# A change to a kernel

A Trainium2 kernel in raw Bass. Each change is traced through the code before it is run; then its result is given, and at the end why.

## The inputs

From the reference program:

~~~python
D_MODEL = 1024
BATCH = 1
SEQ = 256
DEPTH = 2
N_MEM = 256
A_HEADS = 4
A_QK_DIM = 64
A_V_DIM = 2 * A_QK_DIM
A_QK_COLS = A_HEADS * 2 * A_QK_DIM
A_WIDTH = A_HEADS * A_V_DIM
POOL_WINDOWS = (2, 4, 8, 16)
POOL_GROUPS = len(POOL_WINDOWS)
POOL_GROUP_DIM = (D_MODEL // 2) // POOL_GROUPS
POOL_WIDTH = POOL_GROUPS * POOL_GROUP_DIM
EVEN_IN = 2 * A_QK_COLS + A_WIDTH + POOL_WIDTH
EVEN_MIX = A_WIDTH + POOL_WIDTH
CONV_WIDTH = 3
CONV_DIM = D_MODEL
X_HEADS = 4
X_HEAD_DIM = D_MODEL // X_HEADS
D_FF = 4 * D_MODEL
REL_BUCKETS = 32
REL_MAX_EXACT = REL_BUCKETS // 2
REL_MAX_DIST = 128
Q_BLOCK = 128
N_EVEN = (DEPTH + 1) // 2
N_ODD = DEPTH // 2
EPS = 1e-6
DEPTH_2 = 1
FOX_HEADS = 8
FOX_HEAD_DIM = 64
FOX_WIDTH = FOX_HEADS * FOX_HEAD_DIM
RET_HEADS = 4
RET_HEAD_DIM = 128
RET_WIDTH = RET_HEADS * RET_HEAD_DIM
MIX_WIDTH = FOX_WIDTH + RET_WIDTH
D_FF_2 = 4 * D_MODEL
RET_CHUNK = 128
ROPE_BASE = 10000.0
N_MOD = 6
IN_COLS = 4 * FOX_WIDTH + FOX_HEADS + 4 * RET_WIDTH
def setup_inputs(seed=0):
    out = dict(first_inputs(seed))
    for name, value in second_inputs(seed + 1).items():
        if name != "x":
            out[name + "_2"] = value
    return out
def setup_inputs(seed=0):
    import zlib
    import numpy as np
    out = dict(_drawn_inputs(seed))
    spreads = {}
    factors = {'mem_norm_g': 8.0,
     'norm_xattn_g': 8.0,
     'final_norm_g': 2.728,
     'lambda_q1': 8.0,
     'subln_g': 4.621,
     'q_norm_gain_2': 8.0,
     'k_norm_gain_2': 8.0,
     'fox_out_gain_2': 30.102,
     'ret_out_gain_2': 27.244}
    for name, (base, spread) in spreads.items():
        noise = np.random.default_rng([zlib.crc32(name.encode()), seed]).standard_normal(out[name].shape)
        drawn = base * np.exp(spread * noise) if base else spread * noise
        out[name] = __import__('jax').numpy.asarray(drawn.astype(out[name].dtype))
    for name, factor in factors.items():
        out[name] = (out[name] * factor).astype(out[name].dtype)
    return out
~~~

## The kernel

This version passes the check below. Parts that the changes do not touch are left out, as marked.

~~~python
from contextlib import ExitStack
import math
import numpy as np
import concourse.bass as bass
from concourse import mybir
F32 = mybir.dt.float32
F32R = mybir.dt.float32r
BF16 = mybir.dt.bfloat16
ALU = mybir.AluOpType
ACT = mybir.ActivationFunctionType
AX_X = mybir.AxisListType.X
P = 128
D = 1024
S = 256
T = S // P
KC = D // P
NB = 512
HC = KC // 2
HALF = HC * NB
RING = 4
# ... lines 21 to 64 left out
UNIT = {}
# ... lines 66 to 68 left out
    UNIT[_name] = len(UNITS)
# ... lines 70 to 75 left out
ORDER = []
# ... lines 77 to 84 left out
POS = {half: p for p, half in enumerate(ORDER)}
# ... lines 86 to 90 left out
class Signal:
    def __init__(self, sem, labels):
        self.sem = sem
# ... lines 94 to 96 left out
    def at(self, label):
        return self.sem, self.value[label]
    def up(self, label):
        assert self.order[self.raised] == label, (self.order[self.raised], label)
        self.raised += 1
        return self.sem, 1
def constants():
# ... lines 104 to 126 left out
    decay = np.where(diff[:, None, :] >= 0,
# ... lines 128 to 141 left out
def program(nc, ctx, d, out):
    def sb(name, shape, dt=F32):
        return ctx.enter_context(nc.sbuf_tensor(name, shape, dt))
    def sem(name):
        return ctx.enter_context(nc.semaphore(name))
    def signal(name, labels):
        return Signal(sem(name), labels)
    raw = sb("raw", [P, RING, HC, NB])
    hi = sb("hi", [P, RING, HC, NB], F32R)
    lo = sb("lo", [P, RING, HC, NB], F32R)
    xt = sb("xt", [P, KC, 2, S], F32R)
    xt_hi, xt_lo = xt[:, :, 0, :], xt[:, :, 1, :]
    yt_hi = sb("yt_hi", [P, KC, S], F32R)
    yt_lo = sb("yt_lo", [P, KC, S], F32R)
    with nc.sbuf_tensor("mt", [P, KC, 2, S], F32R) as mt:
        mt_hi, mt_lo = mt[:, :, 0, :], mt[:, :, 1, :]
    late = sb("late", [P, 4096])
# ... lines 159 to 162 left out
    ident = sb("ident", [P, P])
# ... lines 164 to 175 left out
    lam = sb("lam", [P, 8])
# ... lines 177 to 181 left out
    gain_col, q_scale = sb("gain_col", [P, KC]), sb("q_scale", [P, T])
    ps = ctx.enter_context(nc.psum_tensor("ps", [P, 8, NB], F32))
# ... lines 184 to 191 left out
    def cut(ap, a):
        return ap.rearrange("p (a b) -> p a b", a=a)
# ... lines 194 to 199 left out
    kv_k, kv_v = w(5120, KC, S), w(7168, T, D)
# ... lines 201 to 203 left out
    gain, gain_rows = w(9216, D), w(9216, P)[0:KC]
    pool_t, a_t = w(10240, 4, S), w(10240, 2, 4, P)
    bucket_m, rel, bias_row = w(10368, 384), w(10752, 4), w(10756, 384)
    diff_o, diff_sq = w(0, 4, S), w(1024, 4, S)
    cq_t, p_t = w(0, KC, S), w(2048, 2, 4, P)
# ... lines 209 to 217 left out
    k_aug, q_aug = late[:, 0:1040], late[:, 1040:2080]
    k_aug = k_aug.rearrange("p (t a b) -> p t a b", t=T, a=8)
    q_aug = q_aug.rearrange("p (t a b) -> p t a b", t=T, a=8)
    head_sq = late[:, 2080:3104].rearrange("p (a b) -> p a b", a=2)
# ... lines 222 to 224 left out
    lf_z, lf_a = late[:, 3104:3360], late[:, 3360:3616]
    lf_nat, cum_junk = late[:, 3616:3632], late[:, 3632:3648]
    mean_sq, tot_sq = late[:, 3648:3712], late[:, 3712:3728]
    head_r, ff_raw = late[:, 3728:3792], late[:, 3792:3856]
    mod_t = (w(3200, P)[0:24], late[0:24, 3856:3984])
    e0, e1a, e1b = cut(hn[:, 0, :], 8), cut(hn[:, 1, :], 4), late[:, 0:1024].rearrange("p (a b) -> p a b", a=4)
    e_t0, e_t1 = w(8192, 8, P), late[:, 1040:3088].rearrange("p (a b) -> p a b", a=16)
    fo_nat, ro_nat = w(9216, T, NB), w(8192, T, NB)
    rq_nat, rk_nat = w(6144, T, NB), w(0, T, NB)
    rq_t, rk_t, rv_nat = w(5120, 4, S), w(6144, 4, S), w(7168, T, NB)
    ret_p, decay_m = w(2048, 4, S + P), w(1024, 4, S)
    gate_m_row, scale_f_row, shift_f_row, gate_f_row = w(0, D), w(10240, D), w(4096, D), w(7168, D)
    gated = w(5120, 2 * T, NB)
    mod_dram = nc.dram_tensor("mod_rows", (48, P), F32, kind="Internal").ap()
    def mod_row(n):
        return bass.AP(tensor=mod_dram.tensor, offset=n * D, ap=[[0, P], [1, D]])
# ... lines 241 to 253 stand in the diff
    bias_stored, out_stored = sem("bias_stored"), sem("out_stored")
    stat_tiles = [(n, t) for n in STATS for t in range(T)]
    norm_tiles = [(n, t) for n in NORMS for t in range(T)]
    EARLY = [("mix0", t) for t in range(T)] + [("mem", t) for t in range(T)]
    SQ_ORDER = []
    for _n in STATS:
        if _n not in ("final", "mix2"):
            SQ_ORDER += [(_n, t, b) for t in range(T) for b in range(2)]
    ROOT_ORDER = [(n, t) for n, t, b in SQ_ORDER if b == 1]
    squares = signal("squares_summed", SQ_ORDER)
    mean_done = signal("mean_done", [x for x in ROOT_ORDER if x[0] != "mlp2"])
# ... lines 265 to 271 stand in the diff
    set_up = sem("constants_set")
    bias_masked = signal("bias_masked", [0, 1])
    pool_y_ready = signal("pool_y_ready", [0, 1])
    YT = [("pool", 0), ("pool", 1), ("diff", 0), ("diff", 1), ("conv", 0), ("conv", 1)]
    yt_ready = signal("yt_ready", YT)
    yt_hi_ready = signal("yt_hi_ready", YT[0:4] + [("x0", hd) for hd in range(4)] + YT[4:6]
                         + [("x1", hd) for hd in range(4)]
# ... lines 279 to 281 left out
    GROUPS = [(name, g) for name in ("d", "x0", "x1") for g in range(4)]
# ... lines 283 to 305 left out
    mod_turned, mod_stored = signal("mod_turned", [0, 1]), sem("mod_stored")
# ... lines 307 to 334 left out
    fill_count = [0] * 8
    def fill(label):
        return fills[label][1]
    def read(label):
        n, _, k = fills[label]
        return freed[n], k
    def free(label):
# ... lines 342 to 349 stand in the diff
    for _u in range(NU):
        name = NAME[_u]
        if (name in ("q0", "q1")
                or (name == "conv" and (_u - UNIT["conv"]) % 3 == 0)
                or (name in ("mlp0", "mlp1", "mlp2") and (_u - UNIT[name]) % 4 < 2
                    and (int(name[3]), (_u - UNIT[name]) // 4, (_u - UNIT[name]) % 4) not in BY_TILE)):
            MERGED.append(_u)
# ... lines 357 to 361 left out
    def _(pe):
        XT, YT_, MT = (xt_hi, xt_lo, xt), (yt_hi, yt_lo), (mt_hi, mt_lo, mt)
        def claim(n, label):
            if claims[n]:
                pe.wait_ge(freed[n], claims[n])
            claims[n] += 1
            fills[label] = (n, None, claims[n])
            return ps[:, n, :]
        def filled_by(mm, label):
            n, _, k = fills[label]
            fill_count[n] += 1
            fills[label] = (n, (filled[n], fill_count[n]), k)
            mm.then_inc(filled[n], 1)
        def used(mm, u, b, label=None):
            p = POS[(u, b)]
            mm.then_inc(half_used, 1)
            if label is not None:
                n, _, k = fills[label]
                fills[label] = (n, (half_used, p + 1), k)
        def need(u, b):
            pe.wait_ge(lo_ready, split_count(POS[(u, b)]))
# ... lines 383 to 385 left out
        def unit_w(u, x, banks, waits=((), ()), hooks={}):
            for b in range(2):
                slot = POS[(u, b)] % RING
                for j in range(4):
# ... lines 390 to 394 left out
                    if b == 0 and j % 2 == 0:
                        claim(banks[j // 2], ("u", u, j // 2))
                    o = ps[:, banks[j // 2], (j % 2) * S:(j % 2 + 1) * S]
                    for k in range(HC):
                        c = b * HC + k
                        for n, (xs, ws) in enumerate(((x[0], hi), (x[0], lo), (x[1], hi))):
                            mm = pe.matmul(o, ws[:, slot, k, j * P:(j + 1) * P], xs[:, c, :],
                                           start=(c == 0 and n == 0 and j % 2 == 0),
                                           stop=(c == KC - 1 and n == 2), skip_group_check=True)
                    if b == 1 and j == 1:
                        filled_by(mm, ("u", u, 0))
                used(mm, u, b, ("u", u, 1) if b else None)
# ... lines 407 to 428 left out
        def tile_half(u, b, x, t, n, first, last, hooks={}, key=None, lower=None):
            slot = POS[(u, b)] % RING
            for k in range(HC):
                if key + (k,) in hooks:
                    hooks[key + (k,)]()
                c = b * HC + k
                for i, (xs, ws) in enumerate(((x[0], hi), (x[0], lo), (x[1], hi))):
                    if lower is not None and k == 0 and i == 2:
                        pe.wait_ge(*lower)
                    mm = pe.matmul(ps[:, n, :], xs[:, c, t * P:(t + 1) * P], ws[:, slot, k, :],
                                   start=(first and k == 0 and i == 0), stop=(last and k == HC - 1 and i == 2),
                                   skip_group_check=True)
            return mm
# ... lines 442 to 483 left out
        def transposes(n, t):
            pe.wait_ge(*normed.at((n, t)))
            for j in range(2):
                o = claim(turn_bank(t, j), (n, t, j))
                for k in range(HC):
                    c = j * HC + k
                    mm = pe.transpose(o[:, k * P:(k + 1) * P], hn[:, t, c * P:(c + 1) * P], ident[:, :])
                filled_by(mm, (n, t, j))
        def transposes_by_half(n, t):
            for j in range(2):
                pe.wait_ge(*rows_ready.at((n, t, j)))
                o = claim(turn_bank(t, j), (n, t, j))
                for k in range(HC):
                    c = j * HC + k
                    mm = pe.transpose(o[:, k * P:(k + 1) * P], hn[:, t, c * P:(c + 1) * P], ident[:, :])
                filled_by(mm, (n, t, j))
# ... lines 500 to 507 left out
        def turn_probs(grp, e, heads, tiles, part=0, n=6):
            o = claim(n, ("t", grp, part))
            for i, (a, b) in enumerate([(a, b) for a in heads for b in tiles]):
                mm = pe.transpose(o[:, i * P:(i + 1) * P], e[:, a, b * P:(b + 1) * P], ident[:, :])
            filled_by(mm, ("t", grp, part))
        def head_sums(name, halves, sq):
            pe.wait_ge(set_up, 4)
            pe.wait_ge(*hsq.at(name))
            o = claim(4, ("h", name))
            n = halves.shape[1]
            for t in range(T):
                for c in range(4):
                    mm = pe.matmul(o[:, (4 * t + c) * n:(4 * t + c + 1) * n],
                                   sq[:, c, t * P:(t + 1) * P], halves, start=True, stop=True,
                                   skip_group_check=True)
            filled_by(mm, ("h", name))
        def head_back(name, wide=None):
            pe.wait_ge(*hinverse.at(name))
            for b in range(2):
                o = claim(4 + b, ("b", name, b))
                for c in (2 * b, 2 * b + 1):
                    for t in range(T):
# ... lines 530 to 532 left out
                        mm = pe.matmul(o[:, (c % 2) * S + t * P:(c % 2) * S + (t + 1) * P],
                                       r, ident[:, :], start=True, stop=True, skip_group_check=True)
                filled_by(mm, ("b", name, b))
        def mod_turn(n, b):
            def run():
                pe.wait_ge(*mod_ready.at(n))
                o = claim(b, ("mod", n))
                filled_by(pe.transpose(o[0:24, 0:P], mod[:, 24 * n:24 * n + 24], ident[:, :]), ("mod", n))
# ... lines 541 to 561 stand in the diff
                pe.wait_ge(*rstd_done.at(("mix0", t)))
                c = stat_tiles.index(("mix0", t))
# ... lines 564 to 592 stand in the diff
        evicted(UNIT["l0_u"])
        for g in range(4):
            n = g // 2
            if g % 2 == 0:
                claim(4 + n, ("pool_t", n))
            for t in range(T):
                mm = pe.matmul(ps[:, 4 + n, (g % 2) * S + t * P:(g % 2 + 1) * S], u_nat[:, t, g * P:(g + 1) * P],
                               pool_m[:, t, g, t * P:], start=(t == 0), stop=(t == T - 1), skip_group_check=True)
            if g % 2 == 1:
                filled_by(mm, ("pool_t", n))
        def pooled():
            for g in range(4):
                n = g // 2
                if g % 2 == 0:
                    pe.wait_ge(*read(("pool_t", n)))
                    claim(6 + n, ("pool_y", n))
                mm = pe.matmul(ps[:, 6 + n, (g % 2) * S:(g % 2 + 1) * S], pool_w[:, g, :], pool_t[:, g, :],
                               start=True, stop=True, skip_group_check=True)
                if g % 2 == 1:
                    filled_by(mm, ("pool_y", n))
        unit_x(UNIT["l0_v"], XT, (2, 3),
               hooks={(0, 1): turn("mem")[0], (1, 0): turn("mem")[1], (1, 1): pooled})
        evicted(UNIT["l0_q"])
        evicted(UNIT["l0_k"])
        def diff_scores(g):
            def run():
                hg, qt = g // 2, g % 2
                nk = P * (qt + 1)
                for s in range(2):
                    o = claim(4 + s, ("s", ("d", g), s))
                    r = slice(64 * s, 64 * s + 64)
                    for a in range(2):
                        mm = pe.matmul(o[:, a * S:a * S + nk], q_t[r, 2 * hg + a, qt * P:(qt + 1) * P],
                                       k_t[r, 2 * hg + a, 0:nk], start=True, stop=True, skip_group_check=True)
                    filled_by(mm, ("s", ("d", g), s))
# ... lines 628 to 633 left out
        def diff_values(g):
            def run():
# ... lines 636 to 639 left out
                if qt == 0:
                    claim(7, ("o", ("d", hg)))
                for a in range(2):
                    for kt in range(qt + 1):
                        mm = pe.matmul(ps[:, 7, a * S + qt * P:a * S + (qt + 1) * P],
                                       v_nat[:, kt, (2 * hg + a) * P:(2 * hg + a + 1) * P],
                                       a_t[:, g % 2, a * (qt + 1) + kt, :],
                                       start=(kt == 0), stop=(kt == qt), skip_group_check=True)
# ... lines 648 to 705 left out
        def cross_out(x, more={}):
            uo, waits, hooks, _ = cross(x)
            late = [("o", (x, 2)), ("o", (x, 3))]
# ... lines 709 to 772 left out
        def forget_sums():
            pe.wait_ge(loaded["const2"], 16)
# ... lines 775 to 836 left out
        def fox_values(qt, b):
            def run():
# ... lines 839 to 843 left out
                for hd in range(8):
                    for kt in range(qt + 1):
                        p = e_t0[:, hd, :] if qt == 0 else e_t1[:, 2 * hd + kt, :]
                        mm = pe.matmul(o[:, hd * 64:(hd + 1) * 64], p, fv_nat[:, kt, hd * 64:(hd + 1) * 64],
                                       start=(kt == 0), stop=(kt == qt), skip_group_check=True)
                filled_by(mm, ("no", "fo", qt))
            return run
        def nat_turned(label, ready, src, t, b):
            def run():
                pe.wait_ge(*ready)
                o = claim(b, label)
                for k in range(4):
                    mm = pe.transpose(o[:, k * P:(k + 1) * P], src[:, t, k * P:(k + 1) * P], ident[:, :])
                filled_by(mm, label)
            return run
        unit_x(UNIT["rk"], XT, (0, 1), hooks={(0, 0): together(fox_turned(0, 6), fox_turned(1, 7)),
# ... lines 860 to 863 left out
        unit_x(UNIT["rv"], XT, (2, 3), hooks={(0, 0): fox_turned(5, 6), (0, 1): fox_values(1, 7), (1, 0): mod_turn(1, 6),
                                              (1, 1): together(*rq_turned)})
        def ret_scores(a):
            def run():
# ... lines 868 to 870 left out
                o = claim(4 + a, ("rs", a))
                pe.matmul(o[:, 0:S], rk_t[:, a, 0:P], rq_t[:, a, :], start=True, stop=True, skip_group_check=True)
                filled_by(pe.matmul(o[:, S:S + P], rk_t[:, a, P:S], rq_t[:, a, P:S], start=True, stop=True,
                                    skip_group_check=True), ("rs", a))
            return run
        unit_x(UNIT["fog"], XT, (0, 1), hooks={(0, 1): together(*rk_turned), (1, 0): together(ret_scores(0), ret_scores(1)),
                                               (1, 1): together(ret_scores(2), ret_scores(3))})
        def ret_values(qt, b):
            def run():
                for t in range(qt + 1):
                    pe.wait_ge(*read(("u", UNIT["rv"], t)))
                o = claim(b, ("no", "ro", qt))
                for a in range(4):
                    pe.wait_ge(*decayed.at((a, 1)))
                    for kt in range(qt + 1):
                        p = ret_p[:, a, qt * P:(qt + 1) * P] if kt == 0 else ret_p[:, a, S:S + P]
                        mm = pe.matmul(o[:, a * P:(a + 1) * P], p, rv_nat[:, kt, a * P:(a + 1) * P],
                                       start=(kt == 0), stop=(kt == qt), skip_group_check=True)
                filled_by(mm, ("no", "ro", qt))
# ... lines 890 to 892 left out
        unit_x(UNIT["rg"], XT, (2, 3), hooks={(0, 1): together(ret_values(0, 4), ret_values(1, 5)),
                                              (1, 0): mixed_turned["fo", 0], (1, 1): mixed_turned["fo", 1]})
        def late_heads(t):
            return lambda: pe.wait_ge(*read(("mixed", "ro", t)))
        pair(UNIT["out2"], ((read(("mixed", "fo", 0)), read(("mixed", "fo", 1))), ()),
             {(0, 0, 1): mixed_turned["ro", 0], (0, 1, 0): mixed_turned["ro", 1],
              (1, 0, 0): late_heads(0), (1, 0, 1): late_heads(1),
              (1, 1, 1, 3): lambda: transposes_by_half("mlp2", 0)})
# ... lines 901 to 914 stand in the diff
            if p == 6:
                sp.dma_start(flat(pool_w), d["pool_w"]).then_inc(loaded["pool"], 16)
                sp.dma_start(work[:, 5120:7168], d["pool"]).then_inc(loaded["pool"], 16)
            if p >= RING:
                sp.wait_ge(lo_ready, split_count(p - RING))
            sp.dma_start(raw[:, p % RING], d["weights"][2 * u + b]).then_inc(landed[p % RING], 16)
        last = UNIT["mlp2"] + 14
        for t in range(T):
            for n in range(2):
                sp.wait_ge(*read(("u", last + n, t)))
                blk = slice(n * NB, (n + 1) * NB)
                sp.dma_start(out[t * P:(t + 1) * P, blk], h[:, t, blk]).then_inc(out_stored, 16)
        sp.wait_ge(out_stored, 64)
    @block.scalar
    def _(act):
        steps = [0]
        halves = [0]
        def step(ins):
            steps[0] += 1
            ins.then_inc(act_step, 1)
            act.wait_ge(act_step, steps[0])
        def landings(p):
# ... lines 937 to 951 stand in the diff
            act.wait_ge(landed[p % RING], 16 * landings(p))
            if p >= RING:
                act.wait_ge(half_used, p - RING + 1)
            if ORDER[p][0] - UNIT["out2"] in (0, 1):
                gains = "retg" if ORDER[p][1] else "foxg"
                for k in range(HC):
                    ins = act.activation(hi[:, p % RING, k], raw[:, p % RING, k], ACT.Copy, scale=col(gains, k))
                ins.then_inc(hi_ready, 1)
            elif ORDER[p][0] in QUERIES:
                act.activation(hi[:, p % RING], raw[:, p % RING], ACT.Copy, scale=1.0 / 16).then_inc(hi_ready, 1)
            else:
                act.activation(hi[:, p % RING], raw[:, p % RING], ACT.Copy).then_inc(hi_ready, 1)
        def hi_in_pieces(p, name):
# ... lines 965 to 968 left out
            act.activation(hi[:, p % RING, 0:2], raw[:, p % RING, 0:2], ACT.Copy).then_inc(*hi_piece.up(name))
            act.activation(hi[:, p % RING, 2:4], raw[:, p % RING, 2:4], ACT.Copy).then_inc(hi_ready, 1)
        def refill(u, b):
            if POS[(u, b)] + RING < NH:
                hi_half(POS[(u, b)] + RING)
        def copy0(u, dst, mid=None, scale=None):
# ... lines 975 to 980 left out
            (act.activation(dst, src, ACT.Copy) if scale is None else act.activation(dst, src, ACT.Copy, scale=scale))\
                .then_inc(*free(("u", u, 0)))
            refill(u, 1)
        def low_parts(u, dst, parts=range(2)):
            for n in parts:
# ... lines 986 to 989 left out
                act.activation(dst[:, 2 * n:2 * n + 2, :], ps[:, b0:b0 + 2, S:NB], ACT.Copy)\
# ... lines 991 to 998 left out
        def sum_squares(n, t, b, src):
            c = 2 * stat_tiles.index((n, t)) + b
            junk = late[:, (2 * t + b) * NB:(2 * t + b + 1) * NB] if n == "mlp2" else hn[:, t, b * NB:(b + 1) * NB]
            act.activation(junk, src[:, b * NB:(b + 1) * NB], ACT.Square, scale=1.0 / 32,
# ... lines 1003 to 1007 left out
        def turned_hi_part(n, t, j, dst):
            act.wait_ge(*fill((n, t, j)))
            act.activation(dst[:, j * HC:(j + 1) * HC, t * P:(t + 1) * P], cut(bank((n, t, j)), HC),
                           ACT.Copy).then_inc(*turned_hi.up((n, t, j)))
# ... lines 1012 to 1014 left out
        def keep_turned(grp, dst, part=0):
# ... lines 1016 to 1018 left out
            act.activation(dst, cut(bank(label), 4)[:, 0:n, :], ACT.Copy).then_inc(*free(label))
        def head_roots(name, n, width):
            act.wait_ge(*fill(("h", name)))
            act.activation(head_inv[:, 0:n], bank(("h", name))[:, 0:n], ACT.Sqrt, bias=eps[:, :], scale=1.0 / width)\
                .then_inc(*free(("h", name)))
        def mod_kept(n):
            act.wait_ge(*fill(("mod", n)))
            act.activation(mod_t[n], bank(("mod", n))[0:24, 0:P], ACT.Copy).then_inc(*free(("mod", n)))
        def split_hi(label, dst, src, *wait):
            act.wait_ge(*wait)
            act.activation(dst, src, ACT.Copy).then_inc(*yt_hi_ready.up(label))
        act.dma_start(ident[:, :], d["ident"]).then_inc(loaded["ident"], 16)
        act.dma_start(gain_rows, d["gains"][0].rearrange("(c p) -> c p", c=KC)).then_inc(loaded["gain_mix0"], 16)
        act.dma_start(bucket_m[0:BUCKETS, :], d["bucket"]).then_inc(loaded["rel"], 16)
        act.dma_start(rel[0:BUCKETS, :], d["rel_bias"]).then_inc(loaded["rel"], 16)
# ... lines 1034 to 1055 stand in the diff
        for pad in (ff_hi, ff_lo):
            act.activation(pad[:, 64:], ident[:, 0:120], ACT.Copy).then_inc(pad_set, 1)
        act.wait_ge(*lam_sums.at(1))
        for n in range(2):
            act.activation(lam[:, 2 + n:3 + n], lam[:, n:n + 1], ACT.Exp).then_inc(*lam_exp.up(n))
        first_rstd = stat_tiles.index(("mix0", 0))
        copy0(UNIT["l0_u"], u_nat[:, 0, :], lambda: act.wait_ge(*rstd_done.at(("mix0", 0))),
# ... lines 1063 to 1065 left out
        act.activation(key_scale, bank("key_scale")[:, 0:S], ACT.Copy).then_inc(*free("key_scale"))
        act.wait_ge(loaded["mem"], 32)
        for t in range(T):
            for b in range(2):
                sum_squares("mem", t, b, mem_rows[:, t, :])
        stream(UNIT["l0_k"])
        for b in range(2):
            act.wait_ge(*fill(("pool_t", b)))
            act.activation(pool_t[:, 2 * b:2 * b + 2, :], cut(bank(("pool_t", b)), 2), ACT.Copy)\
# ... lines 1075 to 1077 left out
        turned_hi_parts("mem", 0, mt_hi)
        turned_hi_parts("mem", 1, mt_hi)
        act.wait_ge(*fill(("u", UNIT["l0_v"], 0)))
        act.activation(v_nat[:, 0, :], bank(("u", UNIT["l0_v"], 0)), ACT.Copy,
                       scale=rstd[:, first_rstd:first_rstd + 1]).then_inc(*free(("u", UNIT["l0_v"], 0)))
        for b in range(2):
            label = ("pool_y", b)
            act.wait_ge(*fill(label))
            for a in range(2):
                g = 2 * b + a
                ins = act.activation(pool_y[:, g, :], cut(bank(label), 2)[:, a, :], ACT.Copy,
                                     scale=col("pool_scale", g))
            ins.then_inc(*free(label))
            split_hi(("pool", b), yt_hi[:, 2 * b:2 * b + 2, :], pool_y[:, 2 * b:2 * b + 2, :],
                     *read(label))
        def diff_exps(g):
# ... lines 1094 to 1096 left out
            for s in range(2):
                for a in range(2):
                    n = 4 * g + 2 * s + a
                    ins = act.activation(e[:, s, a, 0:nk], e[:, s, a, 0:nk], ACT.Exp, bias=shift[:, n:n + 1],
                                         accum_out=total[:, n:n + 1])
            ins.then_inc(*diff_exp.up(g))
        def diff_keep(g):
            keep_turned(("d", g), a_t[:, g % 2, 0:2 * (g % 2 + 1), :])
        def diff_out(hg):
            label = ("o", ("d", hg))
            act.wait_ge(*fill(label))
            act.activation(diff_o[:, 2 * hg:2 * hg + 2, :], cut(bank(label), 2), ACT.Copy).then_inc(*free(label))
# ... lines 1109 to 1122 left out
        act.activation(kv_k[:, 4:6, :], cut(bank(("u", kv0 + 1, 0)), 2), ACT.Copy).then_inc(*free(("u", kv0 + 1, 0)))
# ... lines 1124 to 1172 left out
        def cross(x):
            u, uo = UNIT["q" + x[1]], UNIT["o" + x[1]]
            def exps(hd):
                act.wait_ge(*shift_ready.at((x, hd)))
                e = cut(hn[:, hd // 2, (hd % 2) * NB:(hd % 2 + 1) * NB], 2)
                for t in range(T):
                    n = 2 * hd + t
                    ins = act.activation(e[:, t, :], cut(bank(("s", (x, hd))), 2)[:, t, :], ACT.Exp,
                                         bias=shift[:, n:n + 1], accum_out=total[:, n:n + 1])
                ins.then_inc(*free(("s", (x, hd))))
            def keep(hd):
                act.wait_ge(*fill(("t", (x, hd))))
                act.activation(p_t[:, hd % 2], cut(bank(("t", (x, hd))), 4), ACT.Copy).then_inc(*free(("t", (x, hd))))
# ... lines 1186 to 1247 left out
        act.wait_ge(loaded["ff"], 16)
        act.activation(ff_hi[:, 0:64], ff_raw, ACT.Copy).then_inc(*ff_hi_ready.up(0))
# ... lines 1250 to 1271 left out
        for t in range(T):
            act.wait_ge(*fin_r.at(("1", t)))
            act.activation(h[:, t, :], hgn[:, t, :], ACT.Copy, scale=rstd[:, 14 + t:15 + t]).then_inc(*h_scaled.up(t))
# ... lines 1275 to 1288 left out
        act.wait_ge(loaded["const2"], 16)
        act.wait_ge(*lf_step.at("a"))
        act.activation(lf_a[0:8], lf_a[0:8], ACT.Exp, scale=-1.0).then_inc(*lf_act.up("exp"))
        act.wait_ge(*lf_act.at("exp"))
        act.activation(lf_a[0:8], lf_a[0:8], ACT.Ln, bias=tri_m[0:8, P - 1:P]).then_inc(*lf_act.up("ln"))
        head_squares("fq", 0, ("u", UNIT["fq"], 0), 64)
        act.wait_ge(*fill("lf"))
        act.activation(lf_nat, bank("lf")[:, 0:16], ACT.Copy).then_inc(*free("lf"))
        head_squares("fq", 1, ("u", UNIT["fq"], 1), 64)
        refill(UNIT["fq"], 0)
        def aug_kept(t):
            act.wait_ge(*gk_ready.at(0))
            for i in range(2):
                label = ("aug", "fk", t, i)
                act.wait_ge(*fill(label))
                act.activation(fk_t[0:65, 4 * i:4 * i + 4, t * P:(t + 1) * P], cut(bank(label)[0:65], 4), ACT.Copy,
                               scale=gk[0:65, :]).then_inc(*free(label))
# ... lines 1306 to 1308 left out
        def tile_copy(u, t, dst):
            label = ("u", UNIT[u], t)
            act.wait_ge(*fill(label))
            act.activation(dst, bank(label), ACT.Copy).then_inc(*free(label))
        tile_copy("fv", 0, fv_nat[:, 0, :])
        def fox_exps(g):
# ... lines 1315 to 1317 left out
            for i, hd in enumerate(heads):
                n = 8 * qt + hd
                dst = e0[:, hd, :] if qt == 0 else (e1a if hd < 4 else e1b)[:, hd % 4, :]
                ins = act.activation(dst, bank(("fs", g))[:, i * nk:(i + 1) * nk], ACT.Exp, bias=shift[:, n:n + 1],
                                     accum_out=total[:, n:n + 1])
            ins.then_inc(*free(("fs", g)))
        def fox_kept(n):
# ... lines 1325 to 1327 left out
            act.activation(dst, cut(bank(label), 4), ACT.Copy).then_inc(*free(label))
# ... lines 1329 to 1349 left out
        def rope_kept(x, t, dst):
            label = ("rt", x, t)
            act.wait_ge(*fill(label))
            act.activation(dst[:, :, t * P:(t + 1) * P], cut(bank(label), 4), ACT.Copy).then_inc(*free(label))
# ... lines 1354 to 1382 left out
        hi_in_pieces(POS[(UNIT["mlp2"], 1)], "mlp2")
# ... lines 1384 to 1386 left out
    def _(dve):
        steps = [0]
        halves = [0]
        def step(ins, wait=True):
            steps[0] += 1
            ins.then_inc(vec_step, 1)
            if wait:
                dve.wait_ge(vec_step, steps[0])
        def lo_chunk(p, k):
# ... lines 1396 to 1410 stand in the diff
            dve.wait_ge(hi_ready, split_count(p))
            if ORDER[p][0] - UNIT["out2"] in (0, 1):
                gains = "retg" if ORDER[p][1] else "foxg"
                for k in range(HC):
                    ins = dve.scalar_tensor_tensor(lo[:, p % RING, k], raw[:, p % RING, k], col(gains, k),
                                                   hi[:, p % RING, k].bitcast(F32), ALU.mult, ALU.subtract)
                ins.then_inc(lo_ready, 1)
                return
            if ORDER[p][0] in QUERIES:
                dve.scalar_tensor_tensor(lo[:, p % RING], raw[:, p % RING], 1.0 / 16, hi[:, p % RING].bitcast(F32),
                                         ALU.mult, ALU.subtract).then_inc(lo_ready, 1)
                return
            dve.tensor_tensor(lo[:, p % RING], raw[:, p % RING], hi[:, p % RING].bitcast(F32), ALU.subtract)\
                .then_inc(lo_ready, 1)
        def refill(u, b):
            if POS[(u, b)] + RING < NH:
                lo_half(POS[(u, b)] + RING)
        def lo_piece(p, ks, name):
            assert p == halves[0]
            if ks[1] < HC:
# ... lines 1431 to 1434 left out
            k = slice(*ks)
            ins = dve.tensor_tensor(lo[:, p % RING, k], raw[:, p % RING, k], hi[:, p % RING, k].bitcast(F32),
                                    ALU.subtract)
            if ks[1] < HC:
                step(ins, wait=False)
            else:
                ins.then_inc(lo_ready, 1)
# ... lines 1442 to 1444 left out
        def copy1(u, dst, mid=None, scale=None):
# ... lines 1446 to 1451 left out
            (dve.tensor_copy(dst, src) if scale is None else dve.tensor_scalar(dst, src, scale, None, ALU.mult))\
# ... lines 1453 to 1463 left out
        def add_residual(u, n, t):
            blk = slice(n * NB, (n + 1) * NB)
# ... lines 1466 to 1473 left out
        def add_gated(u, n, t, name):
            blk = slice(n * NB, (n + 1) * NB)
            dve.wait_ge(*gated_done.at((name, t, n)))
            dve.tensor_tensor(h[:, t, blk], h[:, t, blk], gated[:, 2 * t + n, :], ALU.add).then_inc(*free(("u", u + n, t)))
        def scaled_row(n, t, src):
            c = stat_tiles.index((n, t))
            dve.wait_ge(*rstd_done.at((n, t)))
            if n == "mix0" or n == "mem" or n in GAINS:
# ... lines 1482 to 1484 left out
        def turned_lo_part(n, t, j, dst, upper):
            dve.wait_ge(*turned_hi.at((n, t, j)))
            part = (slice(None), slice(j * HC, (j + 1) * HC), slice(t * P, (t + 1) * P))
            dve.tensor_tensor(dst[part], cut(bank((n, t, j)), HC), upper[part].bitcast(F32),
                              ALU.subtract).then_inc(*free((n, t, j)))
# ... lines 1490 to 1492 left out
        def split_lo(label, part, src):
            dve.wait_ge(*yt_hi_ready.at(label))
            dve.tensor_tensor(yt_lo[part], src, yt_hi[part].bitcast(F32), ALU.subtract)\
# ... lines 1496 to 1499 left out
        def head_norm(name, x, gains, gate=None):
            for b in range(2):
                dve.wait_ge(*fill(("b", name, b)))
                for c in (2 * b, 2 * b + 1):
                    ins = dve.scalar_tensor_tensor(x[:, c, :], x[:, c, :], gains[c % len(gains)],
                                                   cut(bank(("b", name, b)), 2)[:, c % 2, :], ALU.mult, ALU.mult)
                    if c % 2 == 0:
                        step(ins, wait=False)
                ins.then_inc(*free(("b", name, b)))
            dve.wait_ge(*read(("b", name, 0)))
            dve.wait_ge(*read(("b", name, 1)))
            if gate is None:
                dve.engine_nop().then_inc(*hnormed.up(name))
            else:
                dve.tensor_tensor(x, x, gate, ALU.mult).then_inc(*hnormed.up(name))
# ... lines 1515 to 1528 stand in the diff
        dve.wait_ge(loaded["lam"], 16)
        for n in range(2):
            dve.tensor_tensor_reduce(lam_in[:, 2 * n, :], lam_in[:, 2 * n, :], lam_in[:, 2 * n + 1, :], 1.0, 0.0,
                                     ALU.mult, ALU.add, lam[:, n:n + 1]).then_inc(*lam_sums.up(n))
        step(dve.tensor_scalar(col("subln"), col("subln"), 1.0 - LAMBDA_INIT, None, ALU.mult), wait=False)
        step(dve.scalar_tensor_tensor(gk[:, :], col("qg"), 64.0 ** -0.5, col("kg"), ALU.mult, ALU.mult))
        dve.memset(gk[64:65, :], 1.0).then_inc(*gk_ready.up(0))
        b_forget = cols[:, COL["b_forget"]]
        dve.wait_ge(loaded["ident"], 16)
        dve.tensor_tensor_reduce(head_inv[:, 0:8], ident[:, 0:8], b_forget, 1.0, 0.0,
                                 ALU.mult, ALU.add, b_col[:, :]).then_inc(*b_col_ready.up(0))
        dve.wait_ge(*lam_exp.at(1))
        dve.scalar_tensor_tensor(lam[:, 4:5], lam[:, 3:4], -LAMBDA_INIT, lam[:, 2:3], ALU.add, ALU.subtract)\
            .then_inc(*lam_ready.up(0))
        first_rstd = stat_tiles.index(("mix0", 0))
        copy1(UNIT["l0_u"], u_nat[:, 1, :], lambda: dve.wait_ge(*rstd_done.at(("mix0", 1))),
              rstd[:, first_rstd + 1:first_rstd + 2])
        copy1(UNIT["l0_q"], q_t[:, 2:4, :])
        dve.wait_ge(*rstd_done.at(("mix0", 0)))
        dve.tensor_scalar(q_scale[:, :], rstd[:, first_rstd:first_rstd + T], 64.0 ** -0.5, None, ALU.mult)\
            .then_inc(*q_scaled.up(0))
        for t in range(T):
            scaled_row("mem", t, mem_rows)
# ... lines 1552 to 1560 left out
        turned_lo_parts("mem", 0, mt_lo, mt_hi)
        turned_lo_parts("mem", 1, mt_lo, mt_hi)
        for b in range(2):
            part = (slice(None), slice(2 * b, 2 * b + 2), slice(None))
# ... lines 1565 to 1568 left out
        def diff_logits(g):
# ... lines 1570 to 1572 left out
            bias = bias1 if qt else bias0
            for s in range(2):
# ... lines 1575 to 1578 left out
                dve.scalar_tensor_tensor(e[:, s, :, 0:nk], cut(bank(label), 2)[:, :, 0:nk], q_scale[:, qt:qt + 1],
                                         bias[:, 2 * hg:2 * hg + 2, 0:nk], ALU.mult, ALU.add)\
                    .then_inc(*free(label))
            cs = slice(4 * g, 4 * g + 4)
# ... lines 1583 to 1585 left out
        def diff_probs(g):
# ... lines 1587 to 1595 left out
            for a in range(2):
                ins = dve.scalar_tensor_tensor(e[:, 0, a, 0:nk], e[:, 1, a, 0:nk],
                                               inv[:, 4 * g + 2 + a:4 * g + 3 + a], e[:, 0, a, 0:nk],
                                               ALU.mult, ALU.add)
            ins.then_inc(*probs_ready.up(("d", g)))
# ... lines 1601 to 1606 left out
        label = ("u", UNIT["l0_v"], 1)
# ... lines 1608 to 1728 left out
        def cross(x):
# ... lines 1730 to 1735 left out
            def probs(hd):
# ... lines 1737 to 1739 left out
                for t in range(T):
                    ins = dve.tensor_scalar(e[:, t, :], e[:, t, :], inv[:, 2 * hd + t:2 * hd + t + 1], None, ALU.mult)
                    if t == 0:
                        step(ins, wait=False)
                ins.then_inc(*probs_ready.up((x, hd)))
# ... lines 1745 to 1768 left out
        def ada_columns(load):
            dve.wait_ge(ada_landed, 16 * (load + 1))
            for n in range(ADA_COLS):
                c = ADA_COLS * load + n
                ins = dve.tensor_tensor_reduce(ada[:, n, :], ada[:, n, :], c_act, 1.0, 0.0, ALU.mult, ALU.add,
                                               mod[:, c:c + 1])
            ins.then_inc(ada_used, 1)
# ... lines 1776 to 1819 left out
        for b in range(2):
# ... lines 1821 to 1834 left out
            for tap in range(3):
                for c in range(4):
                    wcol = col("conv", 8 * tap + 4 * b + c)
                    z = z_pad[:, c, tap:tap + S]
                    if tap == 0:
                        ins = dve.tensor_scalar(conv_y[:, c, :], z, wcol, None, ALU.mult)
                    else:
                        ins = dve.scalar_tensor_tensor(conv_y[:, c, :], z, wcol, conv_y[:, c, :], ALU.mult,
                                                       ALU.add)
                    step(ins, wait=(c == 3))
# ... lines 1845 to 1927 left out
        dve.wait_ge(*fill("ff"))
        dve.tensor_scalar(lf_z[0:8], bank("ff")[0:8, 0:S], b_col[0:8, :], None, ALU.add).then_inc(*free("ff"))
        dve.wait_ge(*read("ff"))
# ... lines 1931 to 1951 left out
        label = ("u", UNIT["fv"], 1)
# ... lines 1953 to 1994 left out
        label = ("u", UNIT["rv"], 1)
# ... lines 1996 to 1998 left out
        def decay(a):
# ... lines 2000 to 2018 left out
        dve.wait_ge(loaded["decay"], 16)
# ... lines 2020 to 2048 left out
    def _(gp):
# ... lines 2050 to 2070 left out
        gp.wait_ge(*read("bias_row"))
        gp.dma_start(row_dram, bias_row[0:4, :]).then_inc(bias_stored, 16)
        gp.dma_start(cols[:, :], d["cols"]).then_inc(loaded["consts"], 16)
        gp.dma_start(lam_in, d["lam"].to_broadcast((P, 4, 64))).then_inc(loaded["lam"], 16)
        for t in range(T):
            gp.dma_start(mem_rows[:, t, :], d["mem"][t * P:(t + 1) * P, :]).then_inc(loaded["mem"], 16)
# ... lines 2077 to 2083 left out
        gp.wait_ge(loaded["ident"], 16)
        gp.tensor_copy(ident_bf[:, :], ident[:, :]).then_inc(set_up, 1)
        roots("mem")
        gp.wait_ge(bias_stored, 32)
        for dst, offset, n in ((bias1, P - 1, S), (bias0, S - 1, P)):
            src = bass.AP(tensor=rows_dram.tensor, offset=offset, ap=[[383, P], [384 * P, 4], [1, n]])
            gp.dma_start(dst, src).then_inc(loaded["bias"], 16)
        next_gain("mem", "x0")
        gp.wait_ge(loaded["bias"], 32)
# ... lines 2093 to 2118 left out
        gp.dma_start(ff_raw, d["ff"].rearrange("p a b -> p (a b)")).then_inc(loaded["ff"], 16)
# ... lines 2120 to 2124 left out
        gp.dma_start(w(10240, 512), d["second"]).then_inc(loaded["const2"], 16)
# ... lines 2126 to 2160 left out
        gp.dma_start(flat(decay_m), d["decay"]).then_inc(loaded["decay"], 16)
# ... lines 2162 to 2178 left out
def kernel(**inputs):
# ... lines 2180 to 2183 left out
    weights = {"ab_in": a["ab_w_in"][0], "conv_in": a["conv_w_in"][0], "conv_out": a["conv_w_out"][0],
# ... lines 2185 to 2225 left out
~~~

## The check

Each version is built for the chip and then run in the instruction-level simulator with its race detector on. The run must end, and the outputs must be finite and agree with the reference within bounds. A version can fail by a data race, a semaphore race, a deadlock, NaN or inf, wrong values, a read of memory that it has not written, or a refusal by the build. The simulator fills memory that was never written with NaN and refuses most reads of bytes that still belong to an earlier tile. The race detector takes semaphore waits and drains, with what follows from them, as order. Queue order serves between TensorE's matmuls and transposes, except in the row-tile case below; on another engine it does not order a compute instruction's write after an earlier compute instruction's read, whatever the distance. It also counts as data races, when nothing orders them, two engines on one PSUM bank and 32-partition quadrant, reads included; two matmuls from different row tiles of one tiling mode into one bank and quadrant; and two Pool instructions in which different Q7 cores both read or both write the same 16 partitions, the cores being counted from each operand's start partition. A wait on an engine's compute instruction covers its earlier compute instructions. Most reads of SBUF or PSUM bytes last written under another tensor's name are refused, padding included.

## Change 1, to the kernel above

~~~diff
--- before.py
+++ after.py
@@ -241,13 +241,13 @@
     row_dram = nc.dram_tensor("bias_row_store", (4, 384), F32, kind="Internal").ap()
     rows_dram = nc.dram_tensor("bias_rows", (4, P, 384), F32, kind="Internal").ap()
     landed = [sem(f"half_landed{n}") for n in range(RING)]
-    chunk_landed = [sem(f"first_chunk_landed{n}") for n in range(2 * HC)]
+    chunk_landed = [sem(f"first_chunks_landed{n}") for n in range(HC)]
     hi_ready, lo_ready = sem("hi_ready"), sem("lo_ready")
     half_used = sem("half_used")
     filled = [sem(f"bank_filled{n}") for n in range(8)]
     freed = [sem(f"bank_freed{n}") for n in range(8)]
     ada_landed, ada_used = sem("ada_landed"), sem("ada_used")
-    loads = (["x0_0", "x0_1", "x1", "ident", "mem", "consts", "rel", "lam", "pool", "bias", "c", "ff", "const2", "decay",
+    loads = (["x0", "x1", "ident", "mem", "consts", "rel", "lam", "pool", "bias", "c", "ff", "const2", "decay",
               "scale_m", "shift_m", "gate_m", "scale_f", "shift_f", "gate_f"]
              + ["gain_" + g for g in GAINS])
     loaded = {name: sem("loaded_" + name) for name in loads}
@@ -265,7 +265,8 @@
     rstd_done = signal("rstd_done", ROOT_ORDER)
     normed = signal("normed", [x for x in norm_tiles if x[0] not in ("mix0", "mix2", "mlp2")])
     turned_hi = signal("transposed_hi", [(n, t, j) for n, t in norm_tiles if n != "mix0" for j in range(2)])
-    x_hi = signal("first_rows_hi", [(t, j, r) for j in range(2) for t in range(T) for r in range(2)])
+    x_hi = signal("first_rows_hi", range(HC))
+    zeroed = sem("zeroed")
     q_scaled = signal("query_scale", [0])
     pad_set = sem("pad_set")
     vec_step, act_step = sem("vector_step"), sem("scalar_step")
@@ -342,8 +343,6 @@
         return freed[fills[label][0]], 1
     def bank(label):
         return ps[:, fills[label][0], :]
-    def first_bank(t, j, r):
-        return 4 + 2 * j + r if t == 0 else 2 + 2 * j + r
     def turn_bank(t, j):
         return 4 + 2 * (T - 1 - t) + j
     MERGED = []
@@ -541,21 +540,39 @@
             return run
         def bias_rows():
             pe.wait_ge(loaded["rel"], 32)
-            o = claim(6, "bias_row")
+            o = claim(3, "bias_row")
             filled_by(pe.matmul(o[0:4, 0:384], rel[0:BUCKETS, :], bucket_m[0:BUCKETS, :], start=True, stop=True),
                       "bias_row")
-        def first_lo(k):
-            return lambda: pe.wait_ge(lo_ready, k + 1)
         def first_rows(t):
-            for j in range(2):
-                pe.wait_ge(loaded[f"x0_{j}" if t == 0 else "x1"], 16)
-                for r in range(2):
-                    label = ("mix0", t, j, r)
-                    o = claim(first_bank(t, j, r), label)
-                    for k in range(2):
-                        c = j * HC + 2 * r + k
-                        mm = pe.transpose(o[:, k * P:(k + 1) * P], h[:, t, c * P:(c + 1) * P], ident[:, :])
-                    filled_by(mm, label)
+            pe.wait_ge(loaded[f"x{t}"], 16)
+            for n in range(HC):
+                o = claim(4 + n, ("mix0", n)) if t == 0 else ps[:, 4 + n, :]
+                for k in range(2):
+                    c = 2 * n + k
+                    mm = pe.transpose(o[:, (2 * k + t) * P:(2 * k + t + 1) * P], h[:, t, c * P:(c + 1) * P],
+                                      ident[:, :])
+                if t == T - 1:
+                    filled_by(mm, ("mix0", n))
+        def first_unit(u):
+            for c in range(KC):
+                b, k = c // HC, c % HC
+                pe.wait_ge(lo_ready, c + 1)
+                if c % 2 == 0:
+                    pe.wait_ge(*read(("mix0", c // 2)))
+                for t in range(T):
+                    if c == 0:
+                        claim(t, ("u", u, t))
+                    for i, (xs, ws) in enumerate(((xt_hi, hi), (xt_hi, lo), (xt_lo, hi))):
+                        mm = pe.matmul(ps[:, t, :], xs[:, c, t * P:(t + 1) * P], ws[:, POS[(u, b)], k, :],
+                                       start=(c == 0 and i == 0), stop=(c == KC - 1 and i == 2),
+                                       skip_group_check=True)
+                    if c == KC - 1 and t == 0:
+                        filled_by(mm, ("u", u, 0))
+                if k == HC - 1:
+                    used(mm, u, b, ("u", u, 1) if b else None)
+        def zero_products(n):
+            for _ in range(n):
+                pe.matmul(ps[:, 2, 0:P], late[:, 0:P], late[:, P:2 * P], start=True, stop=True, skip_group_check=True)
         def key_scales():
             o = claim(6, "key_scale")
             for t in range(T):
@@ -564,29 +581,17 @@
                 mm = pe.matmul(o[:, t * P:(t + 1) * P], rstd[:, c:c + 1].to_broadcast((P, P)), ident[:, :],
                                start=True, stop=True, skip_group_check=True)
             filled_by(mm, "key_scale")
+        pe.wait_ge(zeroed, 1)
+        zero_products(5)
         pe.wait_ge(loaded["ident"], 16)
         pe.wait_ge(loaded["gain_mix0"], 16)
         o = claim(3, "gain_col")
         filled_by(pe.transpose(o[:, 0:KC], gain_rows, ident[0:KC, 0:KC]), "gain_col")
         first_rows(0)
-        u = UNIT["l0_u"]
-        for b in range(2):
-            if b == 1:
-                bias_rows()
-            for t in range(T):
-                if t == 1:
-                    if b == 0:
-                        first_rows(1)
-                    for r in range(2):
-                        pe.wait_ge(*read(("mix0", 1, b, r)))
-                if b == 0:
-                    claim(t, ("u", u, t))
-                mm = tile_half(u, b, XT, t, t, b == 0, b == 1,
-                               {(b, 0, k): first_lo(HC * b + k) for k in range(HC)}, (b, t))
-                if b == 1 and t == 0:
-                    filled_by(mm, ("u", u, 0))
-                if t == 1:
-                    used(mm, u, b, ("u", u, 1) if b else None)
+        bias_rows()
+        first_rows(1)
+        zero_products(3)
+        first_unit(UNIT["l0_u"])
         unit_w(UNIT["l0_q"], XT, (2, 3))
         unit_w(UNIT["l0_k"], XT, (0, 1), hooks={(0, 2): key_scales})
         pe.wait_ge(loaded["pool"], 32)
@@ -901,14 +906,12 @@
         mlp(2, "mlp2", by_tile=True)
     @block.sync
     def _(sp):
-        for j in range(2):
-            half = slice(j * NB, (j + 1) * NB)
-            sp.dma_start(h[:, 0, half], d["x"][0:P, half]).then_inc(loaded[f"x0_{j}"], 16)
+        for t in range(T):
+            sp.dma_start(h[:, t, :], d["x"][t * P:(t + 1) * P, :]).then_inc(loaded[f"x{t}"], 16)
         for p, (u, b) in enumerate(ORDER[0:2]):
-            if p == 1:
-                sp.dma_start(h[:, 1, :], d["x"][P:S, :]).then_inc(loaded["x1"], 16)
-            for k in range(HC):
-                sp.dma_start(raw[:, p, k], d["weights"][2 * u + b][:, k]).then_inc(chunk_landed[HC * p + k], 16)
+            for n in range(2):
+                ks = slice(2 * n, 2 * n + 2)
+                sp.dma_start(raw[:, p, ks], d["weights"][2 * u + b][:, ks]).then_inc(chunk_landed[2 * p + n], 16)
         for p, (u, b) in enumerate(ORDER):
             if p < 2:
                 continue
@@ -937,15 +940,15 @@
             return p // RING + (p % RING > 1)
         def hi_chunk(p, k):
             halves[0] = p + 1
-            act.wait_ge(chunk_landed[HC * p + k], 16)
+            act.wait_ge(chunk_landed[2 * p + k // 2], 16)
             act.activation(hi[:, p, k], raw[:, p, k], ACT.Copy).then_inc(hi_ready, 1)
-        def first_hi(t, j, r):
-            act.wait_ge(*fill(("mix0", t, j, r)))
+        def first_hi(n):
+            label = ("mix0", n)
+            act.wait_ge(*fill(label))
             for k in range(2):
-                c = j * HC + 2 * r + k
-                ins = act.activation(xt_hi[:, c, t * P:(t + 1) * P], bank(("mix0", t, j, r))[:, k * P:(k + 1) * P],
-                                     ACT.Copy, scale=gain_col[:, c:c + 1])
-            ins.then_inc(*x_hi.up((t, j, r)))
+                c = 2 * n + k
+                op = act.activation(xt_hi[:, c, :], cut(bank(label), 2)[:, k, :], ACT.Copy, scale=gain_col[:, c:c + 1])
+            op.then_inc(*x_hi.up(n))
         def hi_half(p):
             assert p == halves[0]
             halves[0] += 1
@@ -1034,22 +1037,19 @@
         act.wait_ge(*fill("gain_col"))
         act.activation(gain_col[:, :], bank("gain_col")[:, 0:KC], ACT.Copy).then_inc(*free("gain_col"))
         act.wait_ge(*read("gain_col"))
-        for p in range(2):
-            first_hi(0, p, 0)
-            hi_chunk(p, 0)
-            first_hi(0, p, 1)
-            for k in range(1, HC):
-                hi_chunk(p, k)
-            for r in range(2):
-                first_hi(1, p, r)
-        act.wait_ge(*fill("bias_row"))
-        act.activation(bias_row[0:4, :], bank("bias_row")[0:4, 0:384], ACT.Copy).then_inc(*free("bias_row"))
+        first_hi(0)
+        for c in range(KC):
+            hi_chunk(c // HC, c % HC)
+            if c == 0:
+                act.wait_ge(*fill("bias_row"))
+                act.activation(bias_row[0:4, :], bank("bias_row")[0:4, 0:384], ACT.Copy).then_inc(*free("bias_row"))
+            if c % 2 and c + 1 < KC:
+                first_hi((c + 1) // 2)
         for k in range(2, RING):
             hi_half(k)
         act.dma_start(gain, d["gains"][1:2, :].to_broadcast((P, D))).then_inc(loaded["gain_mem"], 16)
         for t in range(T):
-            for load in (("x0_0", "x0_1") if t == 0 else ("x1",)):
-                act.wait_ge(loaded[load], 16)
+            act.wait_ge(loaded[f"x{t}"], 16)
             for b in range(2):
                 sum_squares("mix0", t, b, h[:, t, :])
         act.wait_ge(loaded["ident"], 16)
@@ -1396,15 +1396,14 @@
             halves[0] = p + 1
             dve.wait_ge(hi_ready, HC * p + k + 1)
             dve.tensor_tensor(lo[:, p, k], raw[:, p, k], hi[:, p, k].bitcast(F32), ALU.subtract).then_inc(lo_ready, 1)
-        def first_lo(t, j, r):
-            dve.wait_ge(*x_hi.at((t, j, r)))
-            ts = slice(t * P, (t + 1) * P)
+        def first_lo(n):
+            label = ("mix0", n)
+            dve.wait_ge(*x_hi.at(n))
             for k in range(2):
-                c = j * HC + 2 * r + k
-                ins = dve.scalar_tensor_tensor(xt_lo[:, c, ts], bank(("mix0", t, j, r))[:, k * P:(k + 1) * P],
-                                               gain_col[:, c:c + 1], xt_hi[:, c, ts].bitcast(F32), ALU.mult,
-                                               ALU.subtract)
-            ins.then_inc(*free(("mix0", t, j, r)))
+                c = 2 * n + k
+                op = dve.scalar_tensor_tensor(xt_lo[:, c, :], cut(bank(label), 2)[:, k, :], gain_col[:, c:c + 1],
+                                              xt_hi[:, c, :].bitcast(F32), ALU.mult, ALU.subtract)
+            op.then_inc(*free(label))
         def lo_half(p):
             assert p == halves[0]
             halves[0] += 1
@@ -1515,14 +1514,12 @@
         def recip_total(first, n):
             cs = slice(first, first + n)
             step(dve.reciprocal(inv[:, cs], total[:, cs]))
-        for p in range(2):
-            first_lo(0, p, 0)
-            lo_chunk(p, 0)
-            first_lo(0, p, 1)
-            for k in range(1, HC):
-                lo_chunk(p, k)
-            for r in range(2):
-                first_lo(1, p, r)
+        dve.memset(late[:, 0:2 * P], 0.0).then_inc(zeroed, 1)
+        first_lo(0)
+        for c in range(KC):
+            lo_chunk(c // HC, c % HC)
+            if c % 2 and c + 1 < KC:
+                first_lo((c + 1) // 2)
         for k in range(2, RING):
             lo_half(k)
         dve.wait_ge(loaded["consts"], 16)
~~~

### Trace

1. Hunks in order.
- Semaphores: `chunk_landed` shrinks from 8 to 4; `x0_0`, `x0_1` become `x0`.
- `x_hi` labels become 0..3; new semaphore `zeroed`.
- `first_bank` is removed.
- PE helpers: `bias_rows` claims bank 3 instead of 6; `first_rows` fills banks 4..7 with both row tiles; new `first_unit` (banks 0, 1) and `zero_products` (bank 2, reads `late[:, 0:256]`).
- PE program: new order of these calls.
- SP: two whole loads of `h[:, t, :]`; weights of halves 0 and 1 in four DMAs of two chunks.
- ACT: `hi_chunk` waits on `chunk_landed[2 * p + k // 2]`; `first_hi(n)` reads bank 4+n.
- ACT program: new interleave, `bias_row` copy moved forward; waits on `loaded["x0"]`, `loaded["x1"]`.
- DVE: `first_lo(n)`.
- DVE program: memset of `late[:, 0:256]`, new interleave.

2. Weight chunks. SP raises `chunk_landed[2p+n]` once by 16 for `raw[:, p, 2n:2n+2]`. ACT waits at index 2p + k//2: (p,k) = (0,0)→0, (0,3)→1, (1,1)→2, (1,3)→3. Each semaphore has one DMA, so 16 means landed. `lo_chunk` waits `hi_ready >= HC*p+k+1`; ACT raises it eight times in order c = 0..7, as many as before, so `split_count` keeps its meaning. PE waits `lo_ready >= c+1` before reading `hi` and `lo` at `[POS[(u,b)], k]`. `POS` has no `% RING`, and SP loads `ORDER[0:2]` to slots 0 and 1, in range.

3. Layout of the transposes. Bank 4+n gets chunk c = 2n+k, tile t at columns (2k+t)·128: (k,t) = (0,0)→0, (0,1)→128, (1,0)→256, (1,1)→384. `cut(bank(label), 2)[:, k, :]` is columns 256k..256k+255, tile 0 then tile 1, shape [128, 256], which matches `xt_hi[:, c, :]`. Does the second transpose damage the first? The Trainium skill, "PSUM — Partial Sum Buffer", states that `first_mm` clears bits and leaves data, and that transposes packed in one bank are sound since nothing accumulates. The fill is raised on the last transpose of t = 1, after all four writes to that bank. ACT reads after `fill(label)`; DVE reads after `x_hi.at(n)`, raised by ACT's last read, so the two never share the bank.

4. Deadlock question, start. DVE memsets and raises `zeroed`; PE runs five products, the `gain_col` transpose in bank 3, and `first_rows(0)`. `bias_rows` claims bank 3: `claims[3]` is 1, so PE waits `freed[3] >= 1`, raised by ACT's `gain_col` copy, which needs only `filled[3] >= 1`. Then `first_rows(1)` fills banks 4..7, which releases `first_hi(0)`. ACT's `bias_row` copy waits `filled[3] >= 2`, already issued before `first_rows(1)`. In `first_unit`, c = 0 needs `lo_ready >= 1` and `freed[4] >= 1`; DVE does `first_lo(0)` then `lo_chunk(0,0)`. c = 2 needs `freed[5]`, from `first_lo(1)` issued after c = 1; c = 6 needs `freed[7]` from `first_lo(3)` after c = 5. Odd c uses chunks covered by the preceding even wait. ACT depends on PE only up to `first_rows(1)`. No cycle.

5. Later claims. Bank 2: before the change it had one claim (`first_bank(1,0,0)`); now `claims[2]` is 0, and `unit_w(l0_q, (2,3))` claims it without a wait. Only PE wrote it earlier, full-array matmuls, ordered by the queue, and the first q matmul has `start=True`. Bank 3: `claims[3]` is 2, so q waits `freed[3] >= 2`, raised by the `bias_row` copy. `key_scales` claims bank 6 with `claims[6]` = 1 and waits for `first_lo(2)`. GpSimd's `read("bias_row")` resolves to `freed[3] >= 2`, one producer engine, ordered through PE. Counts are derived from the tables and follow along.

6. Row tiles in bank 3. The `gain_col` transpose uses 8 rows from partition 0 and `bias_rows` uses `BUCKETS` rows from partition 0; the wait on `freed[3]` separates them, and also separates `bias_rows` from q. Bank 2 products and q are both 128-row matmuls.

7. Accumulation in `first_unit`. Tile t has its own bank t, `start` at c = 0, i = 0, `stop` at c = 7, i = 2; the groups interleave in different banks. `half_used` rises at c = 3 and c = 7 on the t = 1 matmul, the last reader of the slot. At c = 7, t = 0 carries `filled[0]`, and t = 1 carries `half_used` value 2 as fill of `("u", u, 1)`. No instruction carries two increments.

8. Who writes `late[:, 0:256]` before PE reads it? `dve.memset(late[:, 0:2 * P], 0.0).then_inc(zeroed, 1)`, under the name `late`, and PE waits `zeroed >= 1`. Both operands, `late[:, 0:128]` and `late[:, 128:256]`, are fp32 in SBUF and inside the memset. The product is zero and is never read.

9. Aliasing. `mt` is allocated in a `with` block that closes before `late = sb("late", [P, 4096])`; `mt` is 8·2·256 = 4096 words per partition, the same size, so `late` most likely takes its bytes. Then `late[:, 0:256]` is `mt_hi[:, 0, :]`. Is the later write of `mt_hi` ordered after PE's reads and DVE's memset? `turned_hi_part("mem", ...)` waits `fill((n, t, j))`, raised by a PE transpose issued in the `l0_v` unit, long after `zero_products(3)`; a wait on PE covers its earlier instructions. The memset precedes through `zeroed`. PE's reads of `late` come before any write under `mt`, and `mt` is written under its own name before it is read. Later uses of `late` rewrite it as their own code orders. A remaining question is whether the build objects to bytes read as float32r through `mt` having had a plain fp32 writer under `late`; the Trainium skill does not say.

10. Neighbours. On DVE the memset is followed by `first_lo(0)`, disjoint bytes. The two `xt_lo` writes in `first_lo` touch different chunks. `gain_col` is read by ACT after `act.wait_ge(*read("gain_col"))`, and by DVE after `x_hi`. `bias_row` (work 10756..11139, partitions 0..3) is written after the matmul that reads `rel` and `bucket_m` just below it. `pool_t` overlaps that region; its ACT writes come later, and the order against GpSimd's store depends on lines left out; the copy that releases this store now comes earlier.

11. Removed waits. `x0_0`, `x0_1` are replaced at both users, PE and ACT's `sum_squares`. `first_lo(k)` hooks become the `lo_ready` wait; the reads of `("mix0", 1, b, r)` become `read(("mix0", c // 2))`, which follows `x_hi` and so covers `xt_hi` and `xt_lo`. Whether left-out lines still name the old labels or `first_bank` cannot be seen.

12. Weighing. No printed line gives an unordered access, an ambiguous count or a cycle, and the layout reproduces the same products. The riskiest new access is PE's read of `late[:, 0:256]` over bytes shared with `mt`; `pe.wait_ge(zeroed, 1)` closes its start and `act.wait_ge(*fill((n, t, j)))` closes the later overwrite. The unclaimed writes to bank 2 come second, held by TensorE queue order. The version is expected to pass.

Verdict before the run: it passes the check (chance of passing: 82 in 100).

### Result

The version passed the check. It also gave the right result on a Trainium2 chip.

## Why change 1 passed

A near version failed with a data race:

~~~text
PsumBankConflict: PSUM bank conflict (core 0): DVE READ(ps) and the earlier Activation READ(ps) both use PSUM bank 4, partitions 0-31, and nothing orders them: the earlier instruction is Activation instruction #7 and engine DVE is only synchronized with Activation instructions through #6.
Prior Instruction I-6976 : ACT Activation wait:S[bank_filled4]>=1 out=[dt.float32r@xt_set+512:[[4096, 128], [1, 256]]] in=[dt.float32@ps_set+2304:[[4096, 128], [1, 256]], 0, dt.float32@gain_col_set+1:[[8, 128], [1, 1]], 0] func=ActivationFunctionType.Copy  update:S[first_rows_hi]++1
[cut]
~~~

From that version to this one (the hunks that bear on the fault; 2 others are left out):

~~~diff
--- before.py
+++ after.py
@@ -266,5 +266,5 @@
     normed = signal("normed", [x for x in norm_tiles if x[0] not in ("mix0", "mix2", "mlp2")])
     turned_hi = signal("transposed_hi", [(n, t, j) for n, t in norm_tiles if n != "mix0" for j in range(2)])
-    x_hi, x_lo = signal("first_rows_hi", range(KC)), signal("first_rows_lo", range(0, KC, 2))
+    x_hi = signal("first_rows_hi", range(HC))
     zeroed = sem("zeroed")
     q_scaled = signal("query_scale", [0])
@@ -942,9 +943,11 @@
             act.wait_ge(chunk_landed[2 * p + k // 2], 16)
             act.activation(hi[:, p, k], raw[:, p, k], ACT.Copy).then_inc(hi_ready, 1)
-        def first_hi(c):
-            label = ("mix0", c // 2)
+        def first_hi(n):
+            label = ("mix0", n)
             act.wait_ge(*fill(label))
-            act.activation(xt_hi[:, c, :], cut(bank(label), 2)[:, c % 2, :], ACT.Copy, scale=gain_col[:, c:c + 1])\
-                .then_inc(*x_hi.up(c))
+            for k in range(2):
+                c = 2 * n + k
+                op = act.activation(xt_hi[:, c, :], cut(bank(label), 2)[:, k, :], ACT.Copy, scale=gain_col[:, c:c + 1])
+            op.then_inc(*x_hi.up(n))
         def hi_half(p):
             assert p == halves[0]
@@ -1036,5 +1039,4 @@
         act.wait_ge(*read("gain_col"))
         first_hi(0)
-        first_hi(1)
         for c in range(KC):
             hi_chunk(c // HC, c % HC)
@@ -1395,10 +1397,12 @@
             dve.wait_ge(hi_ready, HC * p + k + 1)
             dve.tensor_tensor(lo[:, p, k], raw[:, p, k], hi[:, p, k].bitcast(F32), ALU.subtract).then_inc(lo_ready, 1)
-        def first_lo(c):
-            label = ("mix0", c // 2)
-            dve.wait_ge(*x_hi.at(c))
-            dve.scalar_tensor_tensor(xt_lo[:, c, :], cut(bank(label), 2)[:, c % 2, :], gain_col[:, c:c + 1],
-                                     xt_hi[:, c, :].bitcast(F32), ALU.mult, ALU.subtract)\
-                .then_inc(*(x_lo.up(c) if c % 2 == 0 else free(label)))
+        def first_lo(n):
+            label = ("mix0", n)
+            dve.wait_ge(*x_hi.at(n))
+            for k in range(2):
+                c = 2 * n + k
+                op = dve.scalar_tensor_tensor(xt_lo[:, c, :], cut(bank(label), 2)[:, k, :], gain_col[:, c:c + 1],
+                                              xt_hi[:, c, :].bitcast(F32), ALU.mult, ALU.subtract)
+            op.then_inc(*free(label))
         def lo_half(p):
             assert p == halves[0]
@@ -1513,9 +1517,8 @@
         dve.memset(late[:, 0:2 * P], 0.0).then_inc(zeroed, 1)
         first_lo(0)
-        first_lo(1)
         for c in range(KC):
             lo_chunk(c // HC, c % HC)
-            if c + 2 < KC:
-                first_lo(c + 2)
+            if c % 2 and c + 1 < KC:
+                first_lo((c + 1) // 2)
         for k in range(2, RING):
             lo_half(k)
~~~

The change packs both row tiles of chunks 2n and 2n+1 into PSUM bank 4+n, and both ScalarE and VectorE read that bank. The deciding rule is in the message and in the Trainium skill, "PSUM — Partial Sum Buffer": two engines on one bank and quadrant collide, reads against reads and disjoint columns included.

In the near version `first_hi(c)` raised `x_hi.up(c)` after each chunk. `first_lo(0)` waited on `x_hi.at(0)` only and read columns 0..255 of bank 4, while `first_hi(1)` could still read columns 256..511. The message names that ScalarE read: `ps_set+2304` is 4·512 + 256, `gain_col_set+1` is c = 1, and `xt_set+512` is chunk 1 of `xt_hi`. VectorE was synchronized through #6 and this read is #7. The VectorE side is likely `first_lo(0)`.

In the passing version `first_hi(n)` reads both halves and raises once, on the last, with `op.then_inc(*x_hi.up(n))`. `first_lo(n)` opens with `dve.wait_ge(*x_hi.at(n))`, so VectorE enters the bank only after ScalarE has left it. TensorE in `first_unit` waits on `read(("mix0", c // 2))` at even c, raised by the second `xt_lo` write, so chunks c and c+1 are both ready.

The trace in hindsight. Step 3 decided it: DVE reads "after `x_hi.at(n)`, raised by ACT's last read", the property the near version lacked: there `first_lo(c)` also waited on `x_hi`, but the wait for chunk 0 was released before ACT's last read of the bank. Step 12 named the read of `late` as riskiest; the near run points to the shared banks instead. Step 9 guessed that `late` takes the bytes of `mt`; the pass shows the build accepts the memset, and leaves the guess unconfirmed. Steps 2, 10 and 11 rested on left-out lines (`split_count`, the `ORDER` table, the order of `pool_t` against GpSimd's store, old labels); the pass settles them for the checker.

To carry over. When a change packs several pieces into one PSUM bank that ScalarE and VectorE both read, check that the semaphore releasing the second engine is raised by the first engine's last access to that bank, not by the piece the second engine needs.
